# A change to a kernel

A Trainium2 kernel in raw Bass. Each change is traced through the code before it is run; then its result is given, and at the end why.

## The inputs

From the reference program:

~~~python
D_MODEL = 1024
BATCH = 1
SEQ = 512
DEPTH = 2
GLA_HEADS = 4
GLA_DK = 64
GLA_DV = 128
GLA_GATE_RANK = 16
GLA_GATE_TAU = 16.0
GLA_CHUNK = 64
ATT_HEADS = 8
ATT_HD = 64
DILATED_BRANCHES = ((128, 1), (512, 4), (2048, 16))
GLA_QK_W = GLA_HEADS * GLA_DK
GLA_V_W = GLA_HEADS * GLA_DV
ATT_W = ATT_HEADS * ATT_HD
AB_IN_W = 2 * GLA_QK_W + 2 * GLA_V_W + GLA_GATE_RANK + 3 * ATT_W
AB_OUT_W = GLA_V_W + ATT_W
D_RNN = 1024
RNN_BLOCKS = 8
RNN_BLOCK_W = D_RNN // RNN_BLOCKS
CONV_W = 4
LRU_C = 8.0
PEER_HEADS = 8
PEER_NKEYS = 128
PEER_EXPERTS = PEER_NKEYS * PEER_NKEYS
PEER_DQ = 256
PEER_TOPK = 16
PEER_BLOCK = 128
NORM_EPS = 1e-6
N_EVEN = (DEPTH + 1) // 2
N_ODD = DEPTH // 2
kernel_name = "hybrid_gla_dilated_rglru_peer"
_drawn_inputs = setup_inputs
def setup_inputs(seed: int = 0) -> dict:
    key = jax.random.key(seed)
    ks = jax.random.split(key, 24)
    nrm = jax.random.normal
    D = D_MODEL
    lru_u = jax.random.uniform(ks[14], (N_ODD, D_RNN), minval=0.9, maxval=0.999)
    lru_a = lru_u ** (1.0 / LRU_C)
    return {
        "x": nrm(ks[0], (BATCH, SEQ, D), jnp.float32),
        "mix_norm": 1.0 + 0.02 * nrm(ks[1], (DEPTH, D)),
        "ffn_norm": 1.0 + 0.02 * nrm(ks[2], (DEPTH, D)),
        "ab_w_in": nrm(ks[3], (N_EVEN, D, AB_IN_W)) * D ** -0.5,
        "gla_w_alpha": nrm(ks[4], (N_EVEN, GLA_GATE_RANK, GLA_QK_W)) * GLA_GATE_RANK ** -0.5,
        "gla_b_alpha": 0.1 * nrm(ks[5], (N_EVEN, GLA_QK_W)),
        "gla_head_gain": 1.0 + 0.02 * nrm(ks[6], (N_EVEN, GLA_V_W)),
        "ab_w_out": nrm(ks[7], (N_EVEN, AB_OUT_W, D)) * AB_OUT_W ** -0.5,
        "c_w_in": nrm(ks[8], (N_ODD, D, 2 * D_RNN)) * D ** -0.5,
        "c_conv_w": nrm(ks[9], (N_ODD, CONV_W, D_RNN)) * CONV_W ** -0.5,
        "c_conv_b": 0.02 * nrm(ks[10], (N_ODD, D_RNN)),
        "c_w_rgate": nrm(ks[11], (N_ODD, RNN_BLOCKS, RNN_BLOCK_W, RNN_BLOCK_W)) * RNN_BLOCK_W ** -0.5,
        "c_b_rgate": 0.02 * nrm(ks[12], (N_ODD, D_RNN)),
        "c_w_igate": nrm(ks[13], (N_ODD, RNN_BLOCKS, RNN_BLOCK_W, RNN_BLOCK_W)) * RNN_BLOCK_W ** -0.5,
        "c_b_igate": 0.02 * nrm(ks[15], (N_ODD, D_RNN)),
        "c_lambda": jnp.log(lru_a) - jnp.log1p(-lru_a),
        "c_w_out": nrm(ks[16], (N_ODD, D_RNN, D)) * D_RNN ** -0.5,
        "peer_w_query": nrm(ks[17], (DEPTH, D, PEER_HEADS * PEER_DQ)) * D ** -0.5,
        "peer_sub_keys": nrm(ks[18], (DEPTH, PEER_HEADS, 2, PEER_NKEYS, PEER_DQ // 2)) * (PEER_DQ // 2) ** -0.5,
        "peer_u": nrm(ks[19], (DEPTH, PEER_EXPERTS, D)) * D ** -0.5,
        "peer_v": nrm(ks[20], (DEPTH, PEER_EXPERTS, D)) * (PEER_HEADS * PEER_TOPK) ** -0.5,
        "final_norm": 1.0 + 0.02 * nrm(ks[21], (D,)),
    }
def setup_inputs(seed=0):
    import zlib
    import numpy as np
    out = dict(_drawn_inputs(seed))
    spreads = {}
    factors = {'ffn_norm': 6.536,
     'gla_b_alpha': 2.842,
     'gla_head_gain': 5.704,
     'c_b_rgate': 64.0,
     'c_b_igate': 39.407,
     'final_norm': 7.54}
    for name, (base, spread) in spreads.items():
        noise = np.random.default_rng([zlib.crc32(name.encode()), seed]).standard_normal(out[name].shape)
        drawn = base * np.exp(spread * noise) if base else spread * noise
        out[name] = __import__('jax').numpy.asarray(drawn.astype(out[name].dtype))
    for name, factor in factors.items():
        out[name] = (out[name] * factor).astype(out[name].dtype)
    return out
~~~

## The kernel

This version passes the check below. Parts that the changes do not touch are left out, as marked.

~~~python
import math
from contextlib import ExitStack
import numpy as np
import concourse.bass as bass
from concourse import mybir
F32 = mybir.dt.float32
I32 = mybir.dt.int32
U32 = mybir.dt.uint32
ALU = mybir.AluOpType
ACT = mybir.ActivationFunctionType
AX = mybir.AxisListType
P = 128
D = 1024
KD = D // P
T = 512
NT = T // P
EPS = 1e-6
BC = 256
GH, GDK, GDV, GRANK, GCHUNK = 4, 64, 128, 16, 64
GPAIRS = GH * GDK // P
GV_W = GH * GDV
GATE_TAU = 16.0
AH, AHD = 8, 64
BRANCHES = ((128, 1), (512, 4), (2048, 16))
RT = D // P
# ... lines 26 to 33 left out
NEG = -3.0e38
# ... lines 35 to 50 left out
    def at(self, name, place, shape, dt=F32):
# ... lines 52 to 60 left out
HALF = T // 2
# ... lines 62 to 74 left out
class Choice:
    PAIRS = PH // 2
    def __init__(self, nc, s, consts, scores, room):
# ... lines 78 to 80 left out
        self.at = room.sb("cand_at", [P, NCAND])
# ... lines 82 to 93 left out
        self.den = room.sb("den", [P, PH])
# ... lines 95 to 103 left out
    def best_of(self, dve, lists):
        nc, low, high = self.nc, slice(0, 8), slice(8, 16)
# ... lines 106 to 108 left out
        for values, copy, best, _ in lists:
            last = nc.vector.match_replace(copy, best[:, low], values, NEG)
        for values, copy, best, at in lists:
# ... lines 112 to 116 left out
        for _, copy, best, at in lists:
# ... lines 118 to 123 left out
    def candidates(self, dve, g, ks=range(2)):
        nc, n, of = self.nc, len(ks), slice(ks[0], ks[-1] + 1)
        halves, own = slice(4 * g + 2 * ks[0], 4 * g + 2 * ks[-1] + 2), self.topf[:, 2 * ks[0]:2 * ks[-1] + 2]
# ... lines 127 to 129 left out
        self.link(dve, nc.vector.tensor_scalar(tf[:, :, 0], tf[:, :, 0], float(NKEYS), None, ALU.mult))
        for src, dst in ((tv, self.cv), (tf, self.ci)):
            for a0, na, nb, at in CAND:
                out = dst[:, of, at:at + na * nb].rearrange("p h (a b) -> p h a b", a=na)
                one = src[:, :, 0, a0:a0 + na].unsqueeze(3).to_broadcast([P, n, na, nb])
                two = src[:, :, 1, 0:nb].unsqueeze(2).to_broadcast([P, n, na, nb])
                last = nc.vector.tensor_tensor(out, one, two, ALU.add)
        self.link(dve, last)
    def greatest(self, dve, g, ks=range(2)):
        of = slice(ks[0], ks[-1] + 1)
# ... lines 140 to 142 left out
        at = self.at[:].unsqueeze(1).to_broadcast([P, PK, NCAND])
# ... lines 144 to 152 left out
    def numbers(self, dve, p, g, ks=range(2)):
        nc = self.nc
        for k in ks:
            last = nc.vector.tensor_reduce(self.idf[:, k * PK:(k + 1) * PK], self.pick[k][:], AX.X, ALU.add)
        self.link(dve, last)
        slots, heads = slice((2 * g + ks[0]) * PK, (2 * g + ks[-1] + 1) * PK), slice(2 * g, 2 * g + 2)
# ... lines 159 to 170 left out
    def gates(self, dve, p, g):
        nc, heads = self.nc, slice(2 * g, 2 * g + 2)
        dve.wait_ge(self.exped, p * self.PAIRS + g + 1)
        self.link(dve, nc.vector.tensor_reduce(self.den[:, heads], self.best[:, heads], AX.X, ALU.add))
        self.link(dve, nc.vector.reciprocal(self.den[:, heads], self.den[:, heads]))
        nc.vector.tensor_tensor(self.gate[:, p % 2, 2 * g * PK:(2 * g + 2) * PK].rearrange("p (h k) -> p h k", h=2), self.best[:, heads],
                                self.den[:, heads].unsqueeze(2).to_broadcast([P, 2, PK]), ALU.mult).then_inc(self.gated, 1)
# ... lines 178 to 191 left out
class Experts:
    def __init__(self, nc, s, choice, A, consts, bank, resid, scale, gain_rows, ring, room):
        self.nc, self.choice, self.ones, self.ps, self.resid, self.scale = nc, choice, consts["diagonal"], bank, resid, scale
# ... lines 195 to 217 left out
    def row_inputs(self, dve, p):
# ... lines 219 to 222 left out
        self.nc.vector.scalar_tensor_tensor(self.ps[:, 6:8], self.resid[:, c].rearrange("p (a d) -> p a d", a=2), self.scale(p),
                                            self.gain[p // NT].rearrange("p (a d) -> p a d", a=2), ALU.mult, ALU.mult).then_inc(self.x_there, 1)
        dve.wait_ge(self.x_there, p + 1)
    def dot(self, dve, p, k):
# ... lines 227 to 229 left out
        self.nc.vector.tensor_tensor_reduce(out=row, in0=row, in1=self.ps[:, 6:8], scale=1.0, scalar=0.0, op0=ALU.mult, op1=ALU.add,
                                            accum_out=self.hid[:, k:k + 1]).then_inc(self.dotted, 1)
# ... lines 232 to 234 left out
    def place(self, act, p, k):
# ... lines 236 to 240 left out
        self.nc.scalar.activation(weight, weight, ACT.Copy, scale=self.choice.gate[:, p % 2, k:k + 1]).then_inc(self.weighed, 1)
# ... lines 242 to 244 left out
        self.nc.scalar.activation(self.diagonal[:, n % DIAGS], self.ones[:], ACT.Copy, scale=weight).then_inc(self.placed, 1)
    def add(self, dve, p):
# ... lines 247 to 251 left out
    def add_columns(self, p, a):
        cols = slice(a * T, (a + 1) * T)
        for r in range(2):
            rows = self.resid[r * SIDE:(r + 1) * SIDE, p % NT, cols]
            last = self.nc.vector.tensor_tensor(rows, self.ps[a * SIDE:(a + 1) * SIDE, 4 + r], rows, ALU.add)
# ... lines 257 to 263 left out
    def sum_rows(self, pe, p, k):
# ... lines 265 to 268 left out
        for a in range(2):
            for r in range(2):
                rows = slice(r * SIDE, (r + 1) * SIDE)
                last = self.nc.tensor.matmul(self.ps[a * SIDE:(a + 1) * SIDE, 4 + r], self.diagonal[rows, n % DIAGS],
                                             self.ring[n % self.bufs][rows, D + a * T:D + (a + 1) * T], start=k == 0, stop=k == HK - 1)
# ... lines 274 to 276 left out
class Weights:
    def __init__(self, nc, s, bufs, bank):
        self.nc, self.bufs, self.ps = nc, bufs, bank
# ... lines 280 to 287 left out
    def product(self, pe, b, xT, by_row, pieces=range(PIECES)):
        nc = self.nc
        w = self.bufs[b % self.count].rearrange("p (k c) -> p k c", k=KD)
        for n in pieces:
            a, d = divmod(n, KD)
            out, cols = self.ps[:, b % 2, a * HALF:(a + 1) * HALF], slice(a * P, (a + 1) * P)
# ... lines 294 to 305 left out
class Norms:
    def __init__(self, nc, s, resid, gains, ident, bank):
        self.nc, self.resid, self.gains, self.ident, self.ps = nc, resid, gains, ident, bank
        self.ss, self.ms, self.root, self.rs = (s.sb(f"n_{x}", [P, 8, 2]) for x in ("ss", "ms", "root", "rs"))
        self.squared, self.mean, self.rooted, self.scaled, self.normed, self.turned, self.x_there = (
            s.sem(f"n_{x}") for x in ("squared", "mean", "rooted", "scaled", "normed", "turned", "x_there"))
    def squares(self, act, n, rows, t):
        c = 2 * (n // 2 % 2) + t
        self.nc.scalar.activation(rows[:, t], self.resid[:, c], ACT.Square, accum_out=self.ss[:, n, t:t + 1]).then_inc(self.squared, 1)
    def rows_scaled(self, act, n, rows):
        act.wait_ge(self.scaled, n + 1)
        for t in range(2):
            c = 2 * (n // 2 % 2) + t
            self.nc.scalar.activation(rows[:, t], self.resid[:, c], ACT.Copy, scale=self.rs[:, n, t:t + 1]).then_inc(self.normed, 1)
# ... lines 320 to 322 left out
    def gain(self, act, n, xT, d, b):
        act.wait_ge(self.turned, 4 * n + d // 2 + 1)
        self.nc.scalar.activation(xT[:, d], self.ps[:, b, (d % 2) * HALF:(d % 2 + 1) * HALF], ACT.Copy,
                                  scale=self.gains[:, 2 * (n % 2) + n // 4, d:d + 1]).then_inc(self.x_there, 1)
# ... lines 327 to 329 left out
    def mean_dve(self, dve, n):
        dve.wait_ge(self.squared, 2 * n + 2)
        self.nc.vector.tensor_scalar(self.ms[:, n], self.ss[:, n], 1.0 / D, EPS, ALU.mult, ALU.add).then_inc(self.mean, 1)
    def scale_dve(self, dve, n):
        dve.wait_ge(self.rooted, n + 1)
        self.nc.vector.reciprocal(self.rs[:, n], self.root[:, n]).then_inc(self.scaled, 1)
    def turn(self, pe, n, rows):
        for t in range(2):
            pe.wait_ge(self.normed, n + t + 1)
            for d in range(KD):
                at = (d % 2) * HALF + t * P
                last = self.nc.tensor.transpose(self.ps[:, d // 2, at:at + P], rows[:, t, d * P:(d + 1) * P], self.ident[:])
                if t == 1 and d % 2 == 1:
                    last.then_inc(self.turned, 1)
    def turn_sums(self, pe, n, i):
        if i >= 2:
            pe.wait_ge(self.x_there, KD * n + 2 * (i - 1))
        for d in (2 * i, 2 * i + 1):
            for t in range(2):
                at = (d % 2) * HALF + t * P
                last = self.nc.tensor.transpose(self.ps[:, 2 + i % 2, at:at + P], self.resid[:, 2 * (n // 2 % 2) + t, d * P:(d + 1) * P], self.ident[:])
        last.then_inc(self.turned, 1)
class Tail:
    def __init__(self, nc, s, A, layer, out_blocks, firsts, weights, norms, bank, resid, scores, keys, q, rows, xT, choice):
        self.nc, self.layer, self.firsts, self.w, self.norms, self.ps, self.resid = nc, layer, firsts, weights, norms, bank, resid
# ... lines 355 to 379 left out
    def act_scores(self, act, hf, i):
# ... lines 381 to 386 left out
        for t in range(2):
            last = self.nc.scalar.activation(self.scores[:, 2 * hf + t, 2 * i:2 * i + 2].rearrange("p o c -> p (o c)"),
                                             self.ps[:, 2 + m % 2, t * 2 * NKEYS:(t + 1) * 2 * NKEYS], ACT.Copy,
                                             scale=self.norms.rs[:, self.n(hf), t:t + 1])
        last.then_inc(self.s_taken, 1)
    def out_dve(self, dve, hf, i):
# ... lines 393 to 395 left out
        self.nc.vector.tensor_tensor(out, self.w.result(b), out, ALU.add).then_inc(self.w.taken, 1)
# ... lines 397 to 433 left out
class First:
# ... lines 435 to 440 left out
    def __init__(self, nc, s, A, weights, norms, bank, resid, ident, place, own, rows):
        self.nc, self.A, self.w, self.norms, self.ps, self.resid, self.ident = nc, A, weights, norms, bank, resid, ident
        self.mixed = rows, own("mixed", 0, [P, 2, D])[0]
        self.xT = place("xT0", 0, [P, KD, HALF])
        self.qk = place("gla_qk", 2048, [P, 2 * GPAIRS, HALF])
        self.gv = place("gla_v", 3072, [P, 2, GV_W])
        self.gg = place("gla_gate", 4096, [P, 2, GV_W])
        self.glr = place("gate_rank", 5120, [P, HALF])
        self.aq = place("att_q", 5376, [P, AH // 2, HALF])
        self.ak = place("att_k", 6400, [P, AH // 2, T])
        self.av = place("att_v", 8448, [P, NT, AH * AHD])
# ... lines 452 to 456 left out
        self.head_gain = place("head_gain", 15872, [P, GV_W])
# ... lines 458 to 463 left out
        self.sg = own("gla_sg", 2048, [P, 2, GV_W])
        self.keN = own("gla_k_rows", 3584, [P, 2, M, P])
        self.sq = own("gla_sq", 2048, [P, 2, GV_W])
        self.sc, self.pr, self.pT, self.bias = (own(f"att_{x}", 1024 * k, [P, 2, T])[1] for k, x in enumerate(("s", "p", "pT", "bias")))
        self.mixT = own("mixT", 0, [P, KD, HALF])
        self.ss, self.root = s.sb("gla_ss", [P, 2, GH]), s.sb("gla_root", [P, 2, GH])
        self.mx, self.nb, self.den, self.rden = (s.sb(f"att_{x}", [P, 2 * 2 * AH]) for x in ("mx", "nb", "den", "rden"))
        names = ("consts ranked glr z_done zb absd ed lnd scand expd ended eke_d ke_there k_turned rows_there dec_there a_done masked kv_done "
                 "states o_done o_taken silu ssd rooted gla_done chain bias0 bias1 qk_done biased neg prob p_turned kept av_done recip av_taken "
                 "m_turned m_there").split()
        (self.consts, self.ranked, self.glr_there, self.z_done, self.zb, self.absd, self.ed, self.lnd, self.scand, self.expd, self.ended, self.eke_d,
         self.ke_there, self.k_turned, self.rows_there, self.dec_there, self.a_done, self.masked, self.kv_done, self.states, self.o_done,
         self.o_taken, self.silu, self.ssd, self.rooted, self.gla_done, self.chain, self.bias0, self.bias1, self.qk_done, self.biased, self.neg,
         self.prob, self.p_turned, self.kept, self.av_done, self.recip, self.av_taken, self.m_turned, self.m_there) = (
             s.sem(f"m_{x}") for x in names)
        self.bias_in = (self.bias0, self.bias1)
# ... lines 480 to 496 left out
    def sp_bias(self, sp, g, h):
        if g and h == 0:
            sp.wait_ge(self.gla_done, g + 1)
        if h >= 2:
            sp.wait_ge(self.biased, g * 2 * AH + 2 * (h - 2) + 2)
        sp.dma_start(self.bias[:, h % 2], self.A["att_bias"][h]).then_inc(self.bias_in[h % 2], 16)
# ... lines 503 to 520 left out
    def gla_scores_pe(self, pe, g, t):
# ... lines 522 to 525 left out
        for h in range(GH):
            m, r = h // 2, slice(GDK * (h % 2), GDK * (h % 2) + GDK)
# ... lines 528 to 530 left out
    def gla_turn_pe(self, pe, g):
# ... lines 532 to 534 left out
        for m in range(GPAIRS):
            for t in range(2):
                at = (m * 2 + t) * P
                last = self.nc.tensor.transpose(self.ps[:, self.T_BANK[g], at:at + P], self.ke[g][:, m, t * P:(t + 1) * P], self.ident[:])
        last.then_inc(self.k_turned, 1)
    def gla_kv_pe(self, pe, g):
        pe.wait_ge(self.rows_there, g + 1)
        pe.wait_ge(self.w.taken, self.until(g, 9))
        for c in range(4 - g):
            r, t = slice(GCHUNK * (c % 2), GCHUNK * (c % 2) + GCHUNK), c // 2
# ... lines 545 to 551 left out
    def gla_out_pe(self, pe, g, t):
        if t == 0:
            pe.wait_ge(self.states, g + 1)
        pe.wait_ge(self.masked, 2 * g + t + 1)
        if t:
            pe.wait_ge(self.o_taken, 2 * g + t)
        for h in range(GH):
            m, hh = h // 2, h % 2
            r, cols, o = slice(GDK * hh, GDK * hh + GDK), slice(m * GDV, (m + 1) * GDV), self.O_BANK[g][hh]
            last = self.nc.tensor.matmul(self.ps[:, o, cols], self.att[:, t, h], self.gv[:, t, h * GDV:(h + 1) * GDV], start=True, stop=False)
            for c in (2 * t, 2 * t + 1):
                half = GCHUNK * (c % 2)
                last = self.nc.tensor.matmul(self.ps[half:half + GCHUNK, o, cols], self.qd[g][r, m, c * GCHUNK:(c + 1) * GCHUNK],
                                             self.state[r, m, c], start=False, stop=True)
        last.then_inc(self.o_done, 1)
    def unit(self, g, u):
        return u // 2, u % 2, 2 * g + u % 2, g * 2 * AH + u
    def raw(self, g, x, t):
# ... lines 570 to 608 stand in the diff
            if d == 0:
                pe.wait_ge(self.gla_done, g + 1)
            for t in range(2):
                at = (d % 2) * HALF + t * P
                last = self.nc.tensor.transpose(self.ps[:, d // 2, at:at + P], self.mixed[g][:, t, d * P:(d + 1) * P], self.ident[:])
            if d % 2 == 1:
                last.then_inc(self.m_turned, 1)
    def out_wait_pe(self, pe, g):
        pe.wait_ge(self.m_there, 4 * (g + 1))
    def in_act(self, act, g, i):
        b = self.FIRST[g] + i
        act.wait_ge(self.w.used, b + 1)
        kind = self.kind(g, i)
        heads, cols = slice(2 * (kind // 3), 2 * (kind // 3) + 2), slice((kind % 2) * HALF, (kind % 2 + 1) * HALF)
        dst = (self.aq[:, heads] if kind in (0, 3) else self.ak[:, heads, g * HALF:(g + 1) * HALF] if kind in (1, 4) else
               self.av[:, 2 * g:2 * g + 2, cols] if kind in (2, 5) else self.qk[:, 2 * (kind - 6):2 * (kind - 6) + 2] if kind < 8 else
               self.gv[:, :, cols] if kind < 10 else self.gg[:, :, cols])
        self.nc.scalar.activation(dst, self.w.result(b), ACT.Copy).then_inc(self.w.taken, 1)
# ... lines 627 to 629 left out
    def gla_logs_act(self, act, g):
# ... lines 631 to 634 left out
        nc.scalar.activation(self.ln[g][:], self.e[g][:], ACT.Exp, scale=-1.0).then_inc(self.ed, 1)
        act.wait_ge(self.ed, g + 1)
        nc.scalar.activation(self.e[g][:], self.ln[g][:], ACT.Ln, bias=1.0).then_inc(self.lnd, 1)
    def gla_decays_act(self, act, g):
        nc = self.nc
        act.wait_ge(self.scand, GPAIRS * (g + 1))
        nc.scalar.activation(self.e[g][:], self.b[g][:], ACT.Exp, scale=1.0 / GATE_TAU).then_inc(self.expd, 1)
        nc.scalar.activation(self.ln[g][:], self.b[g][:], ACT.Exp, scale=-1.0 / GATE_TAU).then_inc(self.expd, 1)
        act.wait_ge(self.ended, g + 1)
        nc.scalar.activation(self.zt[g][:], self.zt[g][:], ACT.Exp, scale=1.0 / GATE_TAU).then_inc(self.eke_d, 1)
# ... lines 645 to 648 left out
    def gla_silu_act(self, act, g, c):
        act.wait_ge(self.ssd, g + 1)
        act.wait_ge(self.w.taken, self.until(g, 10 + c))
        cols = slice(c * BC, (c + 1) * BC)
        self.nc.scalar.activation(self.sg[g][:, :, cols], self.gg[:, :, cols], ACT.Sigmoid).then_inc(self.silu, 1)
    def gla_out_act(self, act, g, t):
        act.wait_ge(self.o_done, 2 * g + t + 1)
        o = self.mixed[g][:, t, 0:GV_W].rearrange("p (m a v) -> p a m v", a=2, v=GDV)
# ... lines 657 to 663 left out
    def att_exp_act(self, act, g, u):
        nc = self.nc
        h, tl, t, x = self.unit(g, u)
        w = (t + 1) * P
        act.wait_ge(self.neg, x + 1)
        if u >= 2:
            act.wait_ge(self.p_turned, x - 1)
        nc.scalar.activation(self.pr[:, x % 2, 0:w], self.sc[:, x % 2, 0:w], ACT.Exp, bias=self.nb[:, x:x + 1], scale=float(AHD) ** -0.5,
                             accum_out=self.den[:, x:x + 1]).then_inc(self.prob, 1)
    def att_keep_act(self, act, g, u):
        nc = self.nc
        h, tl, t, x = self.unit(g, u)
        w = (t + 1) * P
        act.wait_ge(self.p_turned, x + 1)
        if u >= 2:
            act.wait_ge(self.av_done, x - 1)
        nc.scalar.activation(self.pT[:, x % 2, 0:w], self.turned(g, x, t), ACT.Copy).then_inc(self.kept, 1)
# ... lines 681 to 688 left out
    def gla_z_dve(self, dve, g):
        nc = self.nc
        dve.wait_ge(self.z_done, g + 1)
        for m in range(GPAIRS):
            last = nc.vector.tensor_scalar(self.zt[g][:, m], self.ps[:, self.Z_BANK[g], m * HALF:(m + 1) * HALF], self.b_alpha[:, m:m + 1], None,
                                           ALU.add)
# ... lines 695 to 697 left out
    def gla_scan_dve(self, dve, g):
# ... lines 699 to 701 left out
        for m in range(GPAIRS):
            nc.vector.tensor_tensor_scan(b[:, m], self.scan_mask[:], self.ln[g][:, m], 0.0, ALU.mult, ALU.add).then_inc(self.scand, 1)
# ... lines 704 to 707 left out
    def gla_keys_dve(self, dve, g):
# ... lines 709 to 711 left out
        nc.vector.scalar_tensor_tensor(self.qd[g][:], self.qk[:, 0:M], float(GDK) ** -0.5, self.e[g][:], ALU.mult, ALU.mult)
# ... lines 713 to 720 left out
    def gla_states_dve(self, dve, g):
# ... lines 722 to 724 left out
        for c in range(chunks):
            for m in range(GPAIRS):
                at = m * HALF + c // 2 * GDV
                new, end = self.ps[:, self.KV_BANK[g][c % 2], at:at + GDV], (c + 1) * GCHUNK - 1
                last = nc.vector.scalar_tensor_tensor(self.state[:, m, c + 1], self.state[:, m, c], self.e[g][:, m, end:end + 1], new,
                                                      ALU.mult, ALU.add)
# ... lines 731 to 733 left out
    def gla_squares_dve(self, dve, g):
        nc, o = self.nc, self.mixed[g][:, :, 0:GV_W]
        dve.wait_ge(self.o_taken, 2 * g + 2)
        self.link(dve, nc.vector.tensor_tensor(self.sq[g][:], o, o, ALU.mult))
        self.link(dve, nc.vector.tensor_reduce(self.ss[:], self.sq[g][:].rearrange("p t (h v) -> p t h v", v=GDV), AX.X, ALU.add))
        nc.vector.tensor_scalar(self.ss[:], self.ss[:], 1.0 / GDV, EPS, ALU.mult, ALU.add).then_inc(self.ssd, 1)
    def gla_gated_dve(self, dve, g, c):
        dve.wait_ge(self.silu, 2 * g + c + 1)
        cols = slice(c * BC, (c + 1) * BC)
        o, sg = self.mixed[g][:, :, cols], self.sg[g][:, :, cols]
        self.link(dve, self.nc.vector.tensor_tensor(sg, sg, self.gg[:, :, cols], ALU.mult))
        last = self.nc.vector.tensor_tensor(o, o, sg, ALU.mult)
        if c:
            last.then_inc(self.gla_done, 1)
    def gla_scale_dve(self, dve, g):
        nc = self.nc
        dve.wait_ge(self.rooted, g + 1)
        self.link(dve, nc.vector.reciprocal(self.root[:], self.root[:]))
        for t in range(2):
            of = self.mixed[g][:, t, 0:GV_W].rearrange("p (h v) -> p h v", v=GDV)
            last = nc.vector.tensor_tensor(of, of, self.root[:, t].unsqueeze(2).to_broadcast([P, GH, GDV]), ALU.mult)
# ... lines 755 to 783 stand in the diff
    def __init__(self, nc, s, A, weights, norms, tail, bank, xT, xb, gb, xc, ig, av, rows, wr, wi, experts):
        self.nc, self.A, self.w, self.norms, self.tail, self.ps, self.xT, self.xb, self.gb, self.xc = nc, A, weights, norms, tail, bank, xT, xb, gb, xc
        self.ig, self.av, self.rg, self.rows, self.wr, self.wi, self.experts = ig, av, gb, rows, wr, wi, experts
        self.cw, self.vec, self.sp8 = s.sb("conv_w", [P, RT, CONV]), s.sb("vec", [P, 4, RT]), s.sb("sp8", [P, 8, RT])
        self.hc = s.sb("h_carry", [P, RT])
        self.hx = s.sb("h_first", [P, RT])
        self.mid = bank[:, 2:4].rearrange("p b (a t) -> p (b a) t", a=2)
        (self.loaded, self.chain, self.conved, self.carried, self.g_done, self.gated, self.exps, self.lam_abs, self.lam_exp, self.sp_there,
         self.q_there, self.q_rooted, self.y_there, self.a_squared, self.bent, self.mid_read) = (s.sem(f"rec_{x}") for x in (
             "loaded", "chain", "conved", "carried", "g_done", "gated", "exps", "lam_abs", "lam_exp", "sp_there", "q_there", "q_rooted", "y_there",
             "a_squared", "bent", "mid_read"))
        self.links = 0
    LOADED = 7 * 16
    def link(self, dve, ins):
        self.links += 1
        ins.then_inc(self.chain, 1)
        dve.wait_ge(self.chain, self.links)
    def sp_constants(self, sp):
        A = self.A
# ... lines 803 to 808 left out
    def softplus_act(self, act):
# ... lines 810 to 813 left out
        nc.scalar.activation(self.sp8[:, 1], self.sp8[:, 0], ACT.Exp, scale=-1.0).then_inc(self.lam_exp, 1)
# ... lines 815 to 832 left out
    def gate_act(self, act, hf, g):
        nc = self.nc
        act.wait_ge(self.g_done, hf * RT + g + 1)
        nc.scalar.activation(self.rg[hf][:, g], self.ps[:, 2 + g % 2, 0:HALF], ACT.Sigmoid, bias=self.vec[:, 1, g:g + 1])
        nc.scalar.activation(self.ig[hf][:, g], self.ps[:, 2 + g % 2, HALF:], ACT.Sigmoid, bias=self.vec[:, 2, g:g + 1]).then_inc(self.gated, 1)
    def decays_act(self, act, hf):
# ... lines 839 to 841 left out
        for g in range(RT):
            nc.scalar.activation(self.av[:, g], self.rg[hf][:, g], ACT.Exp, scale=self.sp8[:, 6, g:g + 1]).then_inc(self.exps, 1)
# ... lines 844 to 846 left out
        nc.scalar.activation(self.xb[:, :, CONV - 1:], self.av[:], ACT.Square).then_inc(self.a_squared, 1)
    def tangents_act(self, act, hf, h):
# ... lines 849 to 851 left out
        for g in range(M):
            self.nc.scalar.activation(self.mid[:, g], self.rg[hf][:, M * h + g], ACT.Tanh, scale=self.sp8[:, 7, M * h + g:M * h + g + 1]).then_inc(self.bent, 1)
# ... lines 854 to 857 left out
    def conv_dve(self, dve, hf, h, k):
        nc, x, cw, M = self.nc, self.xb, self.cw, RT // 2
        last = CONV - 1
# ... lines 861 to 868 left out
        for g in range(M * h, M * h + M):
            mid, tap, part = self.mid[:, g - M * h], x[:, g, last - k:last - k + HALF], cw[:, g, last - k:CONV - k]
            if k == 0:
                ins = nc.vector.tensor_scalar(mid, tap, part, self.vec[:, 0, g:g + 1], ALU.mult, ALU.add)
            elif k < 3:
                ins = nc.vector.scalar_tensor_tensor(mid, tap, part, mid, ALU.mult, ALU.add)
            else:
                nc.vector.scalar_tensor_tensor(self.xc[:, g], tap, part, mid, ALU.mult, ALU.add).then_inc(self.conved, 1)
# ... lines 877 to 881 left out
    def bend_dve(self, dve, hf, h):
        nc, M, x = self.nc, RT // 2, 2 * hf + h
        g = slice(M * h, M * h + M)
# ... lines 885 to 887 left out
        nc.vector.scalar_tensor_tensor(q, q, 1.0, self.mid, ALU.add, ALU.mult).then_inc(self.q_there, 1)
# ... lines 889 to 894 left out
    def scan_dve(self, dve, hf):
        nc = self.nc
        dve.wait_ge(self.mid_read, 2 * hf + 2)
        if hf:
            self.link(dve, nc.vector.tensor_tensor(self.hx[:], self.av[:, :, 0], self.hc[:], ALU.mult))
            self.link(dve, nc.vector.tensor_tensor(self.xc[:, :, 0], self.xc[:, :, 0], self.hx[:], ALU.add))
        for g in range(RT):
            ins = nc.vector.tensor_tensor_scan(self.ig[hf][:, g], self.av[:, g], self.xc[:, g], 0.0, ALU.mult, ALU.add)
# ... lines 903 to 905 left out
    def y_dve(self, dve, hf):
        dve.wait_ge(self.w.taken, self.FIRST[hf] + self.IN)
        self.nc.vector.tensor_tensor(self.av[:], self.gb[hf][:], self.ig[hf][:], ALU.mult).then_inc(self.y_there, 1)
    def softplus_dve(self, dve):
# ... lines 910 to 912 left out
        self.link(dve, nc.vector.tensor_scalar(tmp, e, 2.0, None, ALU.add))
        self.link(dve, nc.vector.reciprocal(tmp, tmp))
        self.link(dve, nc.vector.tensor_tensor(z, e, tmp, ALU.mult))
        self.link(dve, nc.vector.tensor_tensor(z2, z, z, ALU.mult))
        self.link(dve, nc.vector.tensor_scalar(acc, z2, 1.0 / 17, 1.0 / 15, ALU.mult, ALU.add))
        for k in (13, 11, 9, 7, 5, 3, 1):
            self.link(dve, nc.vector.tensor_tensor(acc, acc, z2, ALU.mult))
            self.link(dve, nc.vector.tensor_scalar(acc, acc, 1.0 / k, None, ALU.add))
# ... lines 921 to 923 left out
        self.link(dve, nc.vector.tensor_tensor(acc, acc, tmp, ALU.add))
# ... lines 925 to 949 left out
class Final:
# ... lines 951 to 957 left out
    def sp(self, sp):
# ... lines 959 to 961 left out
        for a in range(2):
            sp.wait_ge(self.there, NT + a)
            sp.dma_start(self.out[:, NT - 1, a * T:(a + 1) * T], self.rows[:, NT - 1, a * T:(a + 1) * T]).then_inc(self.stored, 16)
# ... lines 965 to 970 left out
    def last_squares_act(self, act):
        for a in range(2):
            act.wait_ge(self.experts.half_added, a + 1)
            cols = slice(a * T, (a + 1) * T)
            self.nc.scalar.activation(self.rows[:, NT - 1, cols], self.resid[:, NT - 1, cols], ACT.Square, scale=float(D) ** -0.5,
                                      accum_out=self.halves[:, a:a + 1]).then_inc(self.squared, 1)
    def last_mean_dve(self, dve):
        dve.wait_ge(self.squared, NT + 1)
        self.nc.vector.scalar_tensor_tensor(self.ms[:, NT - 1:NT], self.halves[:, 0:1], EPS, self.halves[:, 1:2], ALU.add,
                                            ALU.add).then_inc(self.mean, 1)
    def last_dve(self, dve):
        nc, c = self.nc, NT - 1
        dve.wait_ge(self.rooted, NT)
        nc.vector.reciprocal(self.rs[:, c:c + 1], self.root[:, c:c + 1]).then_inc(self.scaled, 1)
        dve.wait_ge(self.scaled, NT)
        for a in range(2):
            cols = slice(a * T, (a + 1) * T)
            nc.vector.scalar_tensor_tensor(self.rows[:, c, cols], self.resid[:, c, cols], self.rs[:, c:c + 1], self.gain[:, cols], ALU.mult,
                                           ALU.mult).then_inc(self.there, 1)
    def squares_act(self, act, c):
        act.wait_ge(self.experts.added, NT + c + 1)
        self.nc.scalar.activation(self.rows[:, c], self.resid[:, c], ACT.Square, accum_out=self.ss[:, c:c + 1]).then_inc(self.squared, 1)
# ... lines 993 to 995 left out
    def mean_dve(self, dve, c):
        dve.wait_ge(self.squared, c + 1)
        self.nc.vector.tensor_scalar(self.ms[:, c:c + 1], self.ss[:, c:c + 1], 1.0 / D, EPS, ALU.mult, ALU.add).then_inc(self.mean, 1)
    def dve(self, dve, c):
        nc = self.nc
        dve.wait_ge(self.rooted, c + 1)
        nc.vector.reciprocal(self.rs[:, c:c + 1], self.root[:, c:c + 1]).then_inc(self.scaled, 1)
# ... lines 1003 to 1011 left out
ATT_AT = 4
# ... lines 1013 to 1021 left out
def trunk(nc, A, out):
    with Scope(nc, "main") as s:
        resid = s.sb("resid", [P, NT, D])
        gains = s.sb("gains", [P, 4, KD])
        ident = s.sb("ident", [P, P])
        iota = s.sb("iota", [P, P])
        diagonal = s.sb("ones", [P, SIDE])
        consts = {"ident": ident, "iota": iota, "diagonal": diagonal}
        bank = s.ps("bank", [P, 8, T])
# ... lines 1031 to 1040 left out
        norms = Norms(nc, s, resid, gains, ident, bank)
        ring = room.sb("ring", [P, BUFS, 2 * D])
        mix0 = First(nc, s, A, weights, norms, bank, resid, ident, place, own, ring[:, 0].rearrange("p (t d) -> p t d", t=2))
# ... lines 1044 to 1047 left out
        xT, av = place("xT1", 4128, [P, KD, HALF]), place("a_gate", 6176, [P, RT, HALF])
# ... lines 1049 to 1053 left out
        scale = lambda p: norms.rs[:, p // 2 * 2 + 1, p % 2:p % 2 + 1]
        experts = Experts(nc, s, choice, A, consts, bank, resid, scale, gain_rows, [ring[:, k] for k in range(BUFS)], room)
        mix1 = Recurrent(nc, s, A, weights, norms, tail1, bank, xT, xb, own("gate_x", 0, [P, RT, HALF]), xc, own("i_gate", 2048, [P, RT, HALF]),
                         av, rows1, wr, wi, experts)
# ... lines 1058 to 1063 left out
        def _(sp):
# ... lines 1065 to 1067 left out
            sp.dma_start(ident[:], A["ident"]).then_inc(loaded[0], 16)
# ... lines 1069 to 1077 left out
            for g in range(2):
# ... lines 1079 to 1086 left out
                for h in range(heads, AH):
# ... lines 1088 to 1107 left out
        def _(act):
# ... lines 1109 to 1116 left out
            for n in range(mix0.IN * weights.PIECES):
# ... lines 1118 to 1132 left out
                if n % 6 == 5 and 0 <= n // 6 - 8 < 2 * AH:
                    mix0.att_exp_act(act, 0, n // 6 - 8)
                if n % 6 == 3 and 0 <= n // 6 - 9 < 2 * AH:
                    mix0.att_keep_act(act, 0, n // 6 - 9)
# ... lines 1137 to 1153 left out
            for p in range(2 * NT):
                hf = 0 if p < NT else 1
                for k in range(HK):
# ... lines 1157 to 1170 left out
                            if k == ends(p, 0, i - 4) + 7:
                                tail0.act_scores(act, 0, i)
                        if k == 46:
                            mix0.rank_act(act, 1)
                        if k == 50:
                            mix0.gla_logs_act(act, 1)
                        if k == 57:
                            mix0.gla_decays_act(act, 1)
                        if k == 70:
                            mix0.gla_rows_act(act, 1)
                        if k in (78, 82):
                            mix0.gla_out_act(act, 1, (k - 78) // 4)
                        if k == 86:
                            mix0.gla_silu_act(act, 1, 0)
                            mix0.gla_silu_act(act, 1, 1)
                        if k == 88:
                            mix0.gla_root_act(act, 1)
                    for i in range(mix0.IN):
# ... lines 1189 to 1199 stand in the diff
                        tail, half = tails[p]
                        for i in range(4):
                            if k == ends(p, OUT_AT[p], i) + (7 if p == 1 else 9):
                                tail.act_gains(act, half, i)
                        if k == ASK_AT[p] + 2:
                            tail.act_squares(act, half)
                        if k == ASK_AT[p] + 6:
                            norms.root_mean(act, tail.n(half))
                        for i in range(PH):
                            if k == ends(p, ASK_AT[p], i) + (3 if p == 1 else 4):
                                tail.act_q(act, half, i)
                            if k == ends(p, ASK_AT[p], i) + (7 if p == 1 else 8):
                                tail.act_scores(act, half, i)
                    if p in (2, 4):
                        if k == 4:
                            mix1.act_squares(act, hf)
                        if k == 5 and p == 2:
                            mix1.softplus_act(act)
# ... lines 1218 to 1245 left out
        def _(dve):
# ... lines 1247 to 1253 left out
            for u in range(2 * AH + 2):
                mix0.att_dve(dve, 0, u)
# ... lines 1256 to 1280 left out
            for p in range(2 * NT):
# ... lines 1282 to 1284 left out
                for k in range(HK):
                    experts.dot(dve, p, k)
                    if p and k == 1:
                        experts.add(dve, p - 1)
# ... lines 1289 to 1298 left out
                    if p == 0:
# ... lines 1300 to 1308 left out
                            choice.picked(dve)
                        if k in (19, 36, 51):
                            choice.numbers(dve, 0, k // 17)
                        if k in (23, 40, 54):
                            choice.gates(dve, 0, k // 18)
                        if k == 49:
                            mix0.gla_z_dve(dve, 1)
                        if k == 53:
                            mix0.gla_scan_dve(dve, 1)
                        if k == 60:
                            mix0.gla_keys_dve(dve, 1)
                        if k in (63, 67):
                            mix0.gla_mask_dve(dve, 1, (k - 63) // 4)
                        if k == 74:
                            mix0.gla_states_dve(dve, 1)
                        if k == 85:
                            mix0.gla_squares_dve(dve, 1)
                        if k == 90:
                            mix0.gla_scale_dve(dve, 1)
# ... lines 1328 to 1336 stand in the diff
                            if k == ends(p, OUT_AT[p], i) + (3 if p == 1 else 5):
                                tail.out_dve(dve, half, i)
                        if k == ASK_AT[p] + 4:
                            norms.mean_dve(dve, tail.n(half))
                        if k == ASK_AT[p] + 8:
                            norms.scale_dve(dve, tail.n(half))
                    if p in (2, 4):
                        if k == 6:
                            norms.mean_dve(dve, p + 2)
                        if k == 8:
                            norms.scale_dve(dve, p + 2)
                        if k == 12 and p == 2:
                            mix1.softplus_dve(dve)
                        if k in (36, 38, 40, 42):
                            mix1.conv_dve(dve, hf, 0, (k - 36) // 2)
                        if k in (50, 52, 54, 56):
                            mix1.conv_dve(dve, hf, 1, (k - 50) // 2)
                        if k in (84, 94):
                            mix1.bend_dve(dve, hf, k // 94)
# ... lines 1356 to 1370 left out
        def _(pe):
            pe.wait_ge(loaded[0], 32)
            mix0.turn_pe(pe, 0)
            for n in range(mix0.IN * weights.PIECES):
# ... lines 1375 to 1379 left out
                if n % 6 == 2 and 0 <= n // 6 - 8 < 2 * AH + 2:
                    mix0.att_pe(pe, 0, n // 6 - 8)
# ... lines 1382 to 1402 left out
            for p in range(2 * NT):
                hf = 0 if p < NT else 1
                for k in range(HK):
                    experts.sum_rows(pe, p, k)
                    if p == 0:
                        if k == 0:
                            pe.wait_ge(norms.x_there, KD * 3)
                        for x in paced(p, k, 0, 4 * weights.PIECES):
                            tail0.pe_query_piece(pe, 0, 4 * weights.PIECES + x)
                        if k == 35:
                            tail0.pe_scores(pe, 0, PH - 1)
                        for x in paced(p, k, IN_AT, mix0.IN * weights.PIECES):
                            mix0.in_piece(pe, 1, x)
                        if k == 42:
                            pe.wait_ge(tail0.s_taken, PH)
                            mix0.rank_pe(pe, 1)
                        if k == 45:
                            mix0.z_pe(pe, 1)
                        if k in (59, 63):
                            mix0.gla_scores_pe(pe, 1, (k - 59) // 4)
                        if k == 66:
                            mix0.gla_turn_pe(pe, 1)
                        if k == 70:
                            mix0.gla_kv_pe(pe, 1)
# ... lines 1427 to 1435 stand in the diff
                            mix0.out_wait_pe(pe, 1)
                    if p in tails:
                        tail, half = tails[p]
                        if k == 4 and p > 1:
                            pe.wait_ge(mix1.y_there, half + 1)
                            pe.wait_ge(mix1.gated, (half + 1) * RT)
                        for x in paced(p, k, OUT_AT[p], 4 * weights.PIECES):
                            tail.pe_out_piece(pe, half, x, av if p > 1 else mix0.mixT[1])
                        for i in range(4):
                            if k == ends(p, OUT_AT[p], i) + (3 if p == 1 else 4):
                                tail.pe_turn(pe, half, i)
                        for x in paced(p, k, ASK_AT[p], PH * weights.PIECES):
                            tail.pe_query_piece(pe, half, x)
                        if k == ends(p, ASK_AT[p], PH - 1) + (3 if p == 1 else 4):
                            tail.pe_scores(pe, half, PH - 1)
                    if p in (2, 4):
                        if k == 8:
                            mix1.turn_pe(pe, hf)
# ... lines 1454 to 1461 left out
def kernel(**inputs):
# ... lines 1463 to 1468 left out
    def columns(v):
        return np.ascontiguousarray(v.reshape(-1, P).T)
    qk, vw, aw = GH * GDK, GV_W, AH * AHD
# ... lines 1472 to 1476 left out
    delta = (T - P) + np.arange(P)[:, None] - np.arange(T)[None, :]
# ... lines 1478 to 1480 left out
    slopes = 2.0 ** (-8.0 * np.arange(1, AH + 1) / AH)
    with np.errstate(divide="ignore"):
        penalty = np.where(count > 0, np.log(np.maximum(count, 1)), -1e30)
    att_bias = (math.sqrt(AHD) * (penalty[:, None, :] - slopes[None, :, None] * delta[:, None, :])).astype(np.float32)
    j, i = np.arange(P)[:, None], np.arange(P)[None, :]
    causal = np.tile(((j <= i) & (j // GCHUNK == i // GCHUNK)).astype(np.int32), (1, GH))
    arrays = {
        "x": x["x"].reshape(T, D),
        "gains": np.stack([columns(x[n][k]) for n in ("mix_norm", "ffn_norm") for k in range(2)], axis=1),
        "ident": np.eye(P, dtype=np.float32),
# ... lines 1491 to 1522 left out
    out = nc.dram_tensor("out_0", (T, D), F32, kind="ExternalOutput").ap()
# ... lines 1524 to 1526 left out
~~~

## The check

Each version is built for the chip and then run in the instruction-level simulator with its race detector on. The run must end, and the outputs must be finite and agree with the reference within bounds. A version can fail by a data race, a semaphore race, a deadlock, NaN or inf, wrong values, a read of memory that it has not written, or a refusal by the build. The simulator fills memory that was never written with NaN and refuses most reads of bytes that still belong to an earlier tile. The race detector takes semaphore waits and drains, with what follows from them, as order. Queue order serves between TensorE's matmuls and transposes, except in the row-tile case below; on another engine it does not order a compute instruction's write after an earlier compute instruction's read, whatever the distance. It also counts as data races, when nothing orders them, two engines on one PSUM bank and 32-partition quadrant, reads included; two matmuls from different row tiles of one tiling mode into one bank and quadrant; and two Pool instructions in which different Q7 cores both read or both write the same 16 partitions, the cores being counted from each operand's start partition. A wait on an engine's compute instruction covers its earlier compute instructions. Most reads of SBUF or PSUM bytes last written under another tensor's name are refused, padding included.

## Change 1, to the kernel above

~~~diff
--- before.py
+++ after.py
@@ -570,39 +570,45 @@
         return self.ps[:, x % 2 if g else 5, 0:(t + 1) * P]
     def turned(self, g, x, t):
         return self.ps[:, 2 if g else 6, 0:(t + 1) * P]
-    def sums(self, g):
-        return self.ps[:, 3 if g else 7, 0:AHD]
-    def att_pe(self, pe, g, u):
-        nc, n = self.nc, 2 * AH
+    def sums(self, g, x):
+        return self.ps[:, 3, x % 2 * AHD:(x % 2 + 1) * AHD] if g else self.ps[:, 7, 0:AHD]
+    def att_qk_pe(self, pe, g, u):
         if u == 0 and g:
             pe.wait_ge(self.gla_done, g + 1)
             pe.wait_ge(self.w.taken, self.FIRST[g] + self.IN)
         if u in (0, AH):
             pe.wait_ge(self.w.taken, self.until(g, 5 if u else 2))
+        h, tl, t, x = self.unit(g, u)
+        r = slice(AHD * (h % 2), AHD * (h % 2) + AHD)
+        if u >= 1 + g:
+            pe.wait_ge(self.biased, x - g)
+        self.nc.tensor.matmul(self.raw(g, x, t), self.aq[r, h // 2, tl * P:(tl + 1) * P],
+                              self.ak[r, h // 2, 0:(t + 1) * P], start=True, stop=True).then_inc(self.qk_done, 1)
+    def att_turn_pe(self, pe, g, u):
+        h, tl, t, x = self.unit(g, u)
+        pe.wait_ge(self.prob, x + 1)
+        if u >= 1:
+            pe.wait_ge(self.kept, x)
+        for k in range(t + 1):
+            last = self.nc.tensor.transpose(self.turned(g, x, t)[:, k * P:(k + 1) * P], self.pr[:, x % 2, k * P:(k + 1) * P], self.ident[:])
+        last.then_inc(self.p_turned, 1)
+    def att_sum_pe(self, pe, g, u):
+        h, tl, t, x = self.unit(g, u)
+        pe.wait_ge(self.kept, x + 1)
+        if u > g * (u % 2):
+            pe.wait_ge(self.av_taken, x - g * (u % 2))
+        for k in range(t + 1):
+            last = self.nc.tensor.matmul(self.sums(g, x), self.pT[:, x % 2, k * P:(k + 1) * P],
+                                         self.av[:, k, h * AHD:(h + 1) * AHD], start=k == 0, stop=k == t)
+        last.then_inc(self.av_done, 1)
+    def att_pe(self, pe, g, u):
+        n = 2 * AH
         if u < n:
-            h, tl, t, x = self.unit(g, u)
-            r = slice(AHD * (h % 2), AHD * (h % 2) + AHD)
-            if u >= 1 + g:
-                pe.wait_ge(self.biased, x - g)
-            nc.tensor.matmul(self.raw(g, x, t), self.aq[r, h // 2, tl * P:(tl + 1) * P],
-                             self.ak[r, h // 2, 0:(t + 1) * P], start=True, stop=True).then_inc(self.qk_done, 1)
+            self.att_qk_pe(pe, g, u)
         if 1 <= u <= n:
-            h, tl, t, x = self.unit(g, u - 1)
-            pe.wait_ge(self.prob, x + 1)
-            if u - 1 >= 1:
-                pe.wait_ge(self.kept, x)
-            for k in range(t + 1):
-                last = nc.tensor.transpose(self.turned(g, x, t)[:, k * P:(k + 1) * P], self.pr[:, x % 2, k * P:(k + 1) * P], self.ident[:])
-            last.then_inc(self.p_turned, 1)
+            self.att_turn_pe(pe, g, u - 1)
         if u >= 2:
-            h, tl, t, x = self.unit(g, u - 2)
-            pe.wait_ge(self.kept, x + 1)
-            if u > 2:
-                pe.wait_ge(self.av_taken, x)
-            for k in range(t + 1):
-                last = nc.tensor.matmul(self.sums(g), self.pT[:, x % 2, k * P:(k + 1) * P],
-                                        self.av[:, k, h * AHD:(h + 1) * AHD], start=k == 0, stop=k == t)
-            last.then_inc(self.av_done, 1)
+            self.att_sum_pe(pe, g, u - 2)
     def mix_turn_pe(self, pe, g):
         pe.wait_ge(self.av_taken, (g + 1) * 2 * AH)
         for d in (4, 5, 6, 7, 0, 1, 2, 3):
@@ -755,29 +761,32 @@
         self.link(dve, last)
         o = self.mixed[g][:, :, 0:GV_W]
         self.link(dve, nc.vector.tensor_tensor(o, o, self.head_gain[:].unsqueeze(1).to_broadcast([P, 2, GV_W]), ALU.mult))
+    def att_bias_dve(self, dve, g, u):
+        h, tl, t, x = self.unit(g, u)
+        w = (t + 1) * P
+        dve.wait_ge(self.bias_in[h % 2], 16 * (g * AH // 2 + h // 2 + 1))
+        dve.wait_ge(self.qk_done, x + 1)
+        if u >= 2:
+            dve.wait_ge(self.prob, x - 1)
+        self.nc.vector.tensor_tensor_reduce(out=self.sc[:, x % 2, 0:w], in0=self.raw(g, x, t), in1=self.bias[:, h % 2, T - w:T],
+                                            scale=1.0, scalar=NEG, op0=ALU.add, op1=ALU.max,
+                                            accum_out=self.mx[:, x:x + 1]).then_inc(self.biased, 1)
+        dve.wait_ge(self.biased, x + 1)
+        self.nc.vector.tensor_scalar(self.nb[:, x:x + 1], self.mx[:, x:x + 1], -float(AHD) ** -0.5, None, ALU.mult).then_inc(self.neg, 1)
+    def att_out_dve(self, dve, g, u):
+        h, tl, t, x = self.unit(g, u)
+        dve.wait_ge(self.prob, x + 1)
+        self.nc.vector.reciprocal(self.rden[:, x:x + 1], self.den[:, x:x + 1]).then_inc(self.recip, 1)
+        dve.wait_ge(self.recip, x + 1)
+        dve.wait_ge(self.av_done, x + 1)
+        self.nc.vector.tensor_scalar(self.mixed[g][:, tl, GV_W + h * AHD:GV_W + (h + 1) * AHD],
+                                     self.sums(g, x),
+                                     self.rden[:, x:x + 1], None, ALU.mult).then_inc(self.av_taken, 1)
     def att_dve(self, dve, g, u):
-        nc, scale = self.nc, float(AHD) ** -0.5
         if u < 2 * AH:
-            h, tl, t, x = self.unit(g, u)
-            w = (t + 1) * P
-            dve.wait_ge(self.bias_in[h % 2], 16 * (g * AH // 2 + h // 2 + 1))
-            dve.wait_ge(self.qk_done, x + 1)
-            if u >= 2:
-                dve.wait_ge(self.prob, x - 1)
-            nc.vector.tensor_tensor_reduce(out=self.sc[:, x % 2, 0:w], in0=self.raw(g, x, t), in1=self.bias[:, h % 2, T - w:T],
-                                           scale=1.0, scalar=NEG, op0=ALU.add, op1=ALU.max,
-                                           accum_out=self.mx[:, x:x + 1]).then_inc(self.biased, 1)
-            dve.wait_ge(self.biased, x + 1)
-            nc.vector.tensor_scalar(self.nb[:, x:x + 1], self.mx[:, x:x + 1], -scale, None, ALU.mult).then_inc(self.neg, 1)
+            self.att_bias_dve(dve, g, u)
         if u >= 2:
-            h, tl, t, x = self.unit(g, u - 2)
-            dve.wait_ge(self.prob, x + 1)
-            nc.vector.reciprocal(self.rden[:, x:x + 1], self.den[:, x:x + 1]).then_inc(self.recip, 1)
-            dve.wait_ge(self.recip, x + 1)
-            dve.wait_ge(self.av_done, x + 1)
-            nc.vector.tensor_scalar(self.mixed[g][:, tl, GV_W + h * AHD:GV_W + (h + 1) * AHD],
-                                    self.sums(g),
-                                    self.rden[:, x:x + 1], None, ALU.mult).then_inc(self.av_taken, 1)
+            self.att_out_dve(dve, g, u - 2)
 class Recurrent:
     IN = 2 * RT // 2
     FIRST = (48, 68)
@@ -1189,11 +1198,14 @@
                         if p * HK + k == ends(0, IN_AT, i) + 3:
                             mix0.in_act(act, 1, i)
                     if p == 1:
-                        u = (k - ATT_AT - 4) // 2
-                        if k % 2 == 0 and 0 <= u < 2 * AH:
-                            mix0.att_exp_act(act, 1, u)
-                        if k % 2 == 0 and 0 < u <= 2 * AH:
-                            mix0.att_keep_act(act, 1, u - 1)
+                        for h in range(AH):
+                            at = k - ATT_AT - 4 * h
+                            if at in (6, 8):
+                                mix0.att_keep_act(act, 1, 2 * h + at // 8)
+                        for h in range(AH):
+                            if k == ATT_AT + 4 * h + 4:
+                                mix0.att_exp_act(act, 1, 2 * h)
+                                mix0.att_exp_act(act, 1, 2 * h + 1)
                         if k == OUT_AT[p]:
                             mix0.mix_turn_act(act, 1)
                     if p in tails:
@@ -1328,9 +1340,13 @@
                         if k in (92, 94):
                             mix0.gla_gated_dve(dve, 1, (k - 92) // 2)
                     if p == 1:
-                        u = (k - ATT_AT - 4) // 2
-                        if k % 2 == 0 and 0 <= u < 2 * AH + 2:
-                            mix0.att_dve(dve, 1, u)
+                        for h in range(AH):
+                            at = k - ATT_AT - 4 * h
+                            if at == 11:
+                                mix0.att_out_dve(dve, 1, 2 * h)
+                                mix0.att_out_dve(dve, 1, 2 * h + 1)
+                            if at in (2, 3):
+                                mix0.att_bias_dve(dve, 1, 2 * h + at - 2)
                     if p in tails:
                         tail, half = tails[p]
                         for i in range(4):
@@ -1427,9 +1443,16 @@
                         if k in (74, 78):
                             mix0.gla_out_pe(pe, 1, (k - 74) // 4)
                     if p == 1:
-                        u = (k - ATT_AT) // 2
-                        if k % 2 == 0 and 0 <= u < 2 * AH + 2:
-                            mix0.att_pe(pe, 1, u)
+                        for h in range(AH):
+                            at = k - ATT_AT - 4 * h
+                            if at == 9:
+                                mix0.att_sum_pe(pe, 1, 2 * h)
+                                mix0.att_sum_pe(pe, 1, 2 * h + 1)
+                            if at == 0:
+                                mix0.att_qk_pe(pe, 1, 2 * h)
+                                mix0.att_qk_pe(pe, 1, 2 * h + 1)
+                            if at in (5, 7):
+                                mix0.att_turn_pe(pe, 1, 2 * h + at // 7)
                         if k == OUT_AT[p] - 4:
                             mix0.mix_turn_pe(pe, 1)
                         if k == OUT_AT[p]:
~~~

### Trace

1. The diff, hunk by hunk.
 - `sums` takes `x`: for g=1 it is bank 3, columns `x % 2 * 64` onward; for g=0 bank 7, columns 0:64.
 - `att_pe` is split into `att_qk_pe` (banks 0/1 or 5, `qk_done`), `att_turn_pe` (bank 2 or 6, `p_turned`) and `att_sum_pe` (bank 3 or 7, `av_done`). The `av_taken` wait becomes `if u > g * (u % 2): pe.wait_ge(self.av_taken, x - g * (u % 2))`.
 - `att_dve` is split into `att_bias_dve` (`biased`, `neg`) and `att_out_dve` (`recip`, `av_taken`).
 - The ACT p=1 loop: keeps at offsets 6 and 8, both exps at offset 4 of each head.
 - The DVE p=1 loop: outs at 11, biases at 2 and 3.
 - The PE p=1 loop: sums at 9, scores at 0, turns at 5 and 7. Heads step by 4 from `ATT_AT = 4`.

2. The g=0 path. `att_sum_pe(pe, 0, u)`: `g * (u % 2)` is 0, so the wait is `u > 0`, `av_taken >= x`, the same as the old `u - 2 > 0` with that x. The score wait `u >= 1` for `biased >= x` is unchanged, and the turn wait `u >= 1` for `kept >= x` too. `att_pe` and `att_dve` call the parts in the old order. Half 0 is equivalent.

3. The issue order for g=1, by hand (x = 16 + u).
 - PE: k=4 scores 0,1; k=8 scores 2,3; k=9 turn 0; k=11 turn 1; k=12 scores 4,5; k=13 sums 0,1 then turn 2; k=15 turn 3; k=16 scores 6,7; k=17 sums 2,3 then turn 4.
 - ACT: k=8 exps 0,1; k=10 keep 0; k=12 keep 1, then exps 2,3; k=14 keep 2; k=16 keep 3, exps 4,5.
 - DVE: k=6,7 biases 0,1; k=10,11 biases 2,3; k=14 bias 4; k=15 outs 0,1, then bias 5; k=19 outs 2,3, then bias 7.
 - Last head, h=7: scores k=32, exps k=36, turns k=37,39, keeps k=38,40, sums k=41, outs k=43.

4. Does this order deadlock? Exp 0 needs `neg >= 17`, given by DVE k=6. Turn 0 needs `prob >= 17` from ACT k=8. Turn 1 needs `kept >= 17` from keep 0 at ACT k=10, which needs only turn 0. Sum 0 needs `kept >= 17`; sum 1 needs `kept >= 18` from ACT k=12. Exp 2 needs `p_turned >= 17` (turn 0). Keep 2 needs `av_done >= 17` from PE k=13, and ACT reaches it at k=14. Turn 3 at k=15 needs `kept >= 19`, keep 2 at ACT k=14. Scores 4 need `biased >= 19`, bias 2 at DVE k=10. Every wait points to an earlier slot. In the last head the sums at k=41 need keep 15 at ACT k=40. No cycle appears in this part.

5. Does `mix_turn_pe`, at `OUT_AT[p] - 4`, come before the last sums? It waits for `av_taken >= 32`, given by the outs at DVE k=43 (previously k=42). The value of `OUT_AT[1]` is left out, as is the ring depth, so this place cannot be decided from the printed lines.

6. SBUF buffers and banks 0 to 2, g=1. `pr[:, x % 2]`: exp u waits `p_turned >= x - 1`, which is turn u-2, its last reader. `sc[:, x % 2]`: bias u waits `prob >= x - 1`, which is exp u-2. `pT[:, x % 2]`: keep u waits `av_done >= x - 1`, which is sum u-2. Score banks 0/1: score u for u >= 2 waits `biased >= x - 1`, which is bias u-2, the last reader of that same bank; scores 0 and 1 use different banks, so bias 0 on bank 0 does not meet score 1 on bank 1. Bank 2: turn u waits `kept >= x`, so keep u-1 has read it, and keep u waits `p_turned >= x + 1`. Across heads, turn 2 at k=13 waits `kept >= 18`, which is keep 1. All of these close by those lines.

7. `bias` slots: `sp_bias` waits `biased >= g * 16 + 2 * (h - 2) + 2`, both units of head h-2. `bias_in` thresholds are unchanged. Statistics `mx`, `nb`, `den`, `rden` have one column per x. No reuse arises there.

8. Bank 3 for g=1, first trip. Sum 0 (u=0): `0 > 0` is false, no `av_taken` wait; it writes bank 3 columns 0:64, then `av_done` becomes 17. Sum 1 (u=1): `1 > 1` is false, again no `av_taken` wait; it waits only for `kept >= 18` and writes bank 3 columns 64:128. Out 0 on DVE waits `prob >= 17`, `recip >= 17`, `av_done >= 17`, then reads `self.sums(g, x)`, bank 3 columns 0:64, all 128 partitions.
 The question is whether out 0's read is ordered with sum 1's matmuls. `av_done >= 17` is met by sum 0 alone; sum 1 gives 18. Sum 1 has no wait on `av_taken`. Neither direction has an edge.

9. Do the separate columns make it harmless? They do not. The Trainium skill's PSUM page says that a TensorE write and a VectorE read on one bank and 32-partition quadrant collide even at disjoint columns. Columns 0:64 and 64:128 of fp32 lie in one 2 KiB bank, and both accesses cover all four quadrants.

10. Does some other edge order them by accident? DVE issues `experts.dot(dve, 1, 15)` before out 0. Its wait lines are left out; a ring slot's reuse could at most bring order from an old `sum_rows`, one ring depth back. PE issues sum 1 after `sum_rows` of k=13, so to cover it the edge would have to come from `sum_rows` of k=14 or later, a ring of one buffer. The `[self.ring[n % self.bufs]]` indexing with `BUFS` slots does not suggest that. Bias 3 and bias 4, earlier in the DVE queue, wait on scores 3 and 4: score 4 is issued at PE k=12, before sum 1 at k=13, so it covers nothing of sum 1. No printed DVE wait ahead of out 0 covers it.

11. Middle and last trips. Sum 6 (x=22): `av_taken >= 22`, out 5 done. Sum 7 (x=23): `23 - 1 = 22`, the same value, so out 6 is not awaited. Out 6 waits `av_done >= 23`, given by sum 6. Sums 14 and 15 (x=30, 31) both wait `av_taken >= 30`, and out 14 waits `av_done >= 31`. The same open pair recurs in all eight heads.

12. Values in bank 3: sum 1's `start=k == 0` clears written-bits over the bank, but sum 0's group has already ended and its data stays. Nothing accumulates onto it later, so the values themselves would not go wrong in the simulator.

13. Weighing. Steps 4, 6 and 7 close; step 5 stays undecidable on left-out constants. Step 8 is an unordered PE write and DVE read of one bank and the same quadrants, present from the first head of the second half, and independent of timing for a detector that follows semaphores. The forecast is a data race: `att_out_dve` of an even unit against `att_sum_pe` of the odd unit, on bank 3.

Verdict before the run: it fails with a data race (chance of passing: 4 in 100).

### Result

The version failed with a data race.

~~~text
PsumBankConflict: PSUM bank conflict (core 0): DVE READ(main_bank) and the earlier PE WRITE(main_bank) both use PSUM bank 3, partitions 0-31, and nothing orders them: the earlier instruction is PE instruction #1444 and engine DVE is only synchronized with PE instructions through #1440.
Prior Instruction I-20700 :  PE Matmult out=[dt.float32@main_bank_set+1600:[[4096, 128], [1, 64]]] in=[dt.float32@main_att_v_80_set+1536:[[2048, 128], [1, 64]], dt.float32@main_att_pT1_116_set+896:[[1024, 128], [1, 128]]] start_tensor_calc=False stop_tensor_calc=True tile_size=(128, 128) tile_position=(0, 0)  update:S[main_m_av_done]++1
Current Instruction I-13969 : DVE TensorScalarPtr wait:S[main_m_av_done]>=17 out=[dt.float32@main_mixed0_71_set+512:[[2048, 128], [1, 64]]] in=[dt.float32@main_bank_set+1536:[[4096, 128], [1, 64]], dt.float32@main_att_rden_set+16:[[32, 128], [1, 1]]] op0=AluOpType.mult reverse0=False op1=AluOpType.bypass reverse1=False apply_transpose=False is_tensor_scalar_addr=False is_scalar_tensor_tensor=False is_tensor_tensor_scan=False negate_second_output=False  update:S[main_m_av_taken]++1
~~~

## Trying a fix

Step 8 found this: I-13969 is out 0, reading main_bank_set+1536 after `av_done>=17`; I-20700 is sum 1, PE #1444, writing +1600 in bank 3, while DVE is synchronized only through #1440. The even out must also wait for its pair's odd sum.

~~~diff
--- before.py
+++ after.py
@@ -779,5 +779,5 @@
         self.nc.vector.reciprocal(self.rden[:, x:x + 1], self.den[:, x:x + 1]).then_inc(self.recip, 1)
         dve.wait_ge(self.recip, x + 1)
-        dve.wait_ge(self.av_done, x + 1)
+        dve.wait_ge(self.av_done, x + 1 + g * (1 - tl))
         self.nc.vector.tensor_scalar(self.mixed[g][:, tl, GV_W + h * AHD:GV_W + (h + 1) * AHD],
                                      self.sums(g, x),
~~~

For g=1 both outs of a head now wait for the odd sum: 18 for the first pair, 32 for the last. The next even sum already waits for both outs, so bank 3 alternates cleanly. Sums at offset 9 need no out of their own head, so no cycle arises; half 0 keeps its counts. The remaining risk is step 5's left-out `OUT_AT[1]`, or a fault the first message hid. Chance of passing: 87 in 100.

The patched version passed the check.

The run confirms that the raised count clears the bank 3 conflict and that step 5's left-out placement does not deadlock; the patched version was not run on a chip. It cures the fault: both sums of a head end before either out reads. It gives up only the overlap of the even out with the odd sum, and keeps the paired sums and both column ranges.

## Why change 1 failed

The rule that decides the case is that two engines may not use one PSUM bank and quadrant unordered, disjoint columns included. It comes from the check and the Trainium skill's PSUM page.

Before the change both units shared columns, and sum 1 waited for `av_taken` >= 17, that is, for out 0.

A chip would be harmed when the accesses overlap: that page states `PSUM_COLLISION` and wrong read data. The timing on a chip is not run.

The trace in hindsight. The forecast was right, and steps 8 and 9, which decided it, hold.

Step 10 rested on the left-out wait lines of `experts.dot` and on a guess about the ring depth. The result settles it: nothing ahead of out 0 orders DVE behind sum 1. Step 5 stayed open on the left-out `OUT_AT`; the patched version keeps that placement of `mix_turn_pe` and passes, so it holds in the check. The trace named no second fault, and none showed.

To carry over. When a change gives two matmul results separate columns of one PSUM bank and drops the wait between them, check that each engine read of one result is ordered with the other's matmuls, either before them or after them, because the conflict is counted by bank and quadrant.
